# A change to a kernel

A Trainium2 kernel in Tile. Each change is traced through the code before it is run; then its result is given, and at the end why.

## The inputs

From the reference program:

~~~python
D_MODEL = 1024
BATCH = 1
SEQ = 1024
DEPTH = 1
CHUNK = 64
Q_BLOCK = 128
NORM_EPS = 1e-6
GDN_HEADS = 4
GDN_HEAD_DIM = 128
GDN_WIDTH = GDN_HEADS * GDN_HEAD_DIM
CONV_WIDTH = 4
MLA_HEADS = 8
MLA_NOPE_DIM = 64
MLA_ROPE_DIM = 32
MLA_V_DIM = 64
MLA_Q_RANK = 256
MLA_KV_RANK = 128
MLA_WIDTH = MLA_HEADS * MLA_V_DIM
ROPE_THETA = 10000.0
MIX_WIDTH = GDN_WIDTH + MLA_WIDTH
D_FF = 4 * D_MODEL
IN_SIZES = (GDN_WIDTH, GDN_WIDTH, GDN_WIDTH, GDN_WIDTH, GDN_HEADS, GDN_HEADS,
            MLA_Q_RANK, MLA_KV_RANK, MLA_ROPE_DIM)
IN_WIDTH = 4 * GDN_WIDTH + 2 * GDN_HEADS + MLA_Q_RANK + MLA_KV_RANK + MLA_ROPE_DIM
CONV_WIDTH_2 = 512
CONV_GROUPS = 8
CONV_TAPS = 3
N_HEADS = 8
HEAD_DIM = 64
ATTN_WIDTH = N_HEADS * HEAD_DIM
D_FF_2 = 4 * D_MODEL
N_MOD = 6
EPS = 1e-6
IN_COLS = 3 * CONV_WIDTH_2 + 3 * ATTN_WIDTH + 2 * D_MODEL
_drawn_inputs = setup_inputs
def setup_inputs(seed=0):
    out = dict(first_inputs(seed))
    for name, value in second_inputs(seed + 1).items():
        if name != "x":
            out[name + "_2"] = value
    return out
def setup_inputs(seed=0):
    import zlib
    import numpy as np
    out = dict(_drawn_inputs(seed))
    spreads = {}
    factors = {'q_norm': 3.555,
     'b_ada_2': 5.437,
     'g_post_mix_2': 4.236,
     'g_pre_mlp_2': 4.196,
     'g_post_mlp_2': 4.137}
    for name, (base, spread) in spreads.items():
        noise = np.random.default_rng([zlib.crc32(name.encode()), seed]).standard_normal(out[name].shape)
        drawn = base * np.exp(spread * noise) if base else spread * noise
        out[name] = __import__('jax').numpy.asarray(drawn.astype(out[name].dtype))
    for name, factor in factors.items():
        out[name] = (out[name] * factor).astype(out[name].dtype)
    return out
~~~

## The kernel

This version passes the check below. Parts that the changes do not touch are left out, as marked.

~~~python
import numpy as np
from contextlib import ExitStack, contextmanager
import concourse.bass as bass
import concourse.tile as tile
from concourse import mybir
from concourse._compat import with_exitstack
F32 = mybir.dt.float32
F32R = mybir.dt.float32r
I32 = mybir.dt.int32
AF = mybir.ActivationFunctionType
ALU = mybir.AluOpType
AX = mybir.AxisListType
PSUM = bass.MemoryType.PSUM
DRAM = bass.MemoryType.DRAM
P = 128
S = 1024
D = 1024
NT = S // P
KT = D // P
EPS = 1e-6
LEVELS = (1, 2, 4, 8, 16, 32, 64)
C_ID = 0
C_ONE = 128
C_LE = 256
C_GT = 384
C_ST = 512
C_LV = 640
C_FR = C_LV + 128 * len(LEVELS)
C_END = C_FR + 16
R_PRE1, R_FFN1, R_PRE2, R_MLP2 = 0, 8, 16, 24
R_QN, R_KVN, R_CW1, R_CW2, R_C, R_END = 32, 34, 35, 83, 95, 103
def constants():
    i = np.arange(P)
    c = np.zeros((P, C_END), np.float32)
    c[:, C_ID:C_ID + P] = i[:, None] == i[None, :]
    c[:, C_ONE:C_ONE + P] = 1.0
    c[:, C_LE:C_LE + P] = i[:, None] <= i[None, :]
    c[:, C_GT:C_GT + P] = i[:, None] > i[None, :]
    c[:, C_ST:C_ST + P] = i[:, None] < i[None, :]
    for n, s in enumerate(LEVELS):
        j, k = i[:, None], i[None, :]
        c[:, C_LV + n * P:C_LV + (n + 1) * P] = (
            (j // (2 * s) == k // (2 * s)) & (j % (2 * s) < s) & (k % (2 * s) >= s))
    c[:, C_FR:] = np.float32(10000.0) ** (-np.arange(0, 32, 2, dtype=np.float32) / np.float32(32))
    return c
def r32(ap):
    return ap.bitcast(F32)
@with_exitstack
def tile_two_blocks(ctx: ExitStack, tc: tile.TileContext, I, out, stop_at=None, dbg=None):
    nc = tc.nc
    PE, ACT, DVE, POOL, SP = nc.tensor, nc.scalar, nc.vector, nc.gpsimd, nc.sync
    dbg = dbg or {}
    mark = dbg.get("mark", lambda label: None)
    const = ctx.enter_context(tc.tile_pool(name="const", bufs=1))
    sm = ctx.enter_context(tc.tile_pool(name="sm", bufs=4))
    wp = ctx.enter_context(tc.tile_pool(name="wp", bufs=2))
    dr = ctx.enter_context(tc.tile_pool(name="dr", bufs=1, space=DRAM))
    ps = {}
    @contextmanager
    def banks(**sizes):
        with ExitStack() as es:
            for nm, n in sizes.items():
                ps[nm] = es.enter_context(tc.tile_pool(name="ps_" + nm, bufs=n, space=PSUM, reuse_waits="tile"))
            yield
    def sbuf(name, bufs):
        return tc.tile_pool(name=name, bufs=bufs, reuse_waits="tile")
    def interleave(*streams):
        live = [[0.0, n, g, float(total)] for n, (g, total) in enumerate(streams)]
        while live:
            live.sort(key=lambda e: e[:2])
            e = live[0]
            try:
                e[0] += next(e[2]) / e[3]
            except StopIteration:
                live.pop(0)
    def scratch(name, shape):
        return dr.tile(list(shape), F32, name=name)
    x_dr = [scratch(f"xres{i}", (S, D)) for i in range(3)]
    qkv_dr = scratch("qkv_dr", (1536, S))
    gate_dr = scratch("gate_dr", (S, 512))
    mq_dr = [scratch(f"mq{i}", (8, 96, S)) for i in range(2)]
    mk_dr = [scratch(f"mk{i}", (512, S)) for i in range(2)]
    mr_dr = [scratch(f"mr{i}", (32, S)) for i in range(2)]
    mv_dr = [scratch(f"mv{i}", (S, 512)) for i in range(2)]
    sq_dr = [scratch(f"sq{i}", (512, S)) for i in range(2)]
    sk_dr = [scratch(f"sk{i}", (512, S)) for i in range(2)]
    sv_dr = [scratch(f"sv{i}", (S, 512)) for i in range(2)]
    yc_dr = [scratch(f"yc{i}", (512, S)) for i in range(2)]
    so_dr = [scratch(f"so{i}", (512, S)) for i in range(2)]
    sig_dr = scratch("sig", (2 * D, S))
    mod_dr = scratch("mod", (6, D))
    mrg_dr = [scratch(f"mrg{i}", (D, S)) for i in range(2)]
    mix_dr = [scratch(f"mix{i}", (D, S)) for i in range(2)]
    def mm_tile(n=512, name="mm"):
        t = ps["mm"].tile([P, 512], F32, name=name, tag="mm")
        return t[:, :n]
    def tr_tile(name="tr"):
        return ps["tr"].tile([P, 512], F32, name=name, tag="tr")
    def mm3(ps, parts):
        n, last = 0, 3 * len(parts) - 1
        for lh, ll, rh, rl in parts:
            for l, r in ((lh, rh), (lh, rl), (ll, rh)):
                PE.matmul(ps, l, r, start=n == 0, stop=n == last)
                n += 1
    def split(hi, lo, src, scale=None):
        if scale is None:
            ACT.copy(hi, src)
            DVE.tensor_tensor(out=lo, in0=src, in1=r32(hi), op=ALU.subtract)
        else:
            ACT.activation(hi, src, AF.Identity, scale=scale)
            DVE.scalar_tensor_tensor(out=lo, in0=src, scalar=scale, in1=r32(hi), op0=ALU.mult, op1=ALU.subtract)
    def load_w(src, a, n):
        raw = wp.tile([P, 2112], F32, name="w_raw", tag="w_raw", bufs=1)[:, :a * n]
        wh = wp.tile([P, 2112], F32R, name="w_hi", tag="w_hi")[:, :a * n]
        wl = wp.tile([P, 2112], F32R, name="w_lo", tag="w_lo")[:, :a * n]
        v = lambda t: t.rearrange("p (a n) -> p a n", a=a)
        SP.dma_start(v(raw), src)
        split(wh, wl, raw)
        return v(wh), v(wl)
    def w_cols(w, c0, n):
        return load_w(w[:, c0:c0 + n].rearrange("(k p) n -> p k n", p=P), w.shape[0] // P, n)
    def rsqrt(ssq, scale, eps, n=1, name="rs"):
        v = sm.tile([P, n], F32, name=name + "v")
        r = sm.tile([P, n], F32, name=name + "r")
        a = sm.tile([P, n], F32, name=name + "a")
        o = sm.tile([P, n], F32, name=name + "o")
        DVE.tensor_scalar(v, ssq, float(scale), float(eps), ALU.mult, ALU.add)
        ACT.activation(r, v, AF.Ln)
        ACT.activation(r, r, AF.Exp, scale=-0.5)
        DVE.scalar_tensor_tensor(out=a, in0=v, scalar=-0.5, in1=r, op0=ALU.mult, op1=ALU.mult)
        DVE.tensor_tensor(out=a, in0=a, in1=r, op=ALU.mult)
        DVE.scalar_tensor_tensor(out=o, in0=a, scalar=1.5, in1=r, op0=ALU.add, op1=ALU.mult)
        return o
    def log1pexp_nabs(t, src):
        ACT.activation(t, src, AF.Abs)
        ACT.activation(t, t, AF.Exp, scale=-1.0)
        ACT.activation(t, t, AF.Ln, bias=1.0)
    def sigmoid(t, src):
        log1pexp_nabs(t, src)
        DVE.scalar_tensor_tensor(out=t, in0=src, scalar=0.0, in1=t, op0=ALU.min, op1=ALU.subtract)
        ACT.activation(t, t, AF.Exp)
    def bcast_row(dst, vec, n):
        SP.dma_start(dst, vec.rearrange("(o n) -> o n", o=1).broadcast_to([P, n]))
    cst = const.tile([P, C_LE], F32, name="cst")
# ... lines 145 to 147 left out
    vec = const.tile([P, R_END], F32, name="vec")
    def col(r):
        return vec[:, r:r + 1]
    with sbuf("setup", 1) as st, banks(tr=1):
        rows = st.tile([R_END, P], F32, name="rows")
        for r, nm, k in ((R_PRE1, "mix_pre_norm", 8), (R_FFN1, "ffn_pre_norm", 8), (R_PRE2, "g_pre_mix_2", 8),
                         (R_MLP2, "g_pre_mlp_2", 8), (R_QN, "q_norm", 2), (R_KVN, "kv_norm", 1), (R_C, "c_2", 8)):
            SP.dma_start(rows[r:r + k, :], I[nm][0].rearrange("(k p) -> k p", p=P))
        SP.dma_start(rows[R_CW1:R_CW1 + 48, :], I["conv_w"][0].rearrange("t (i p) -> (t i) p", p=P))
        SP.dma_start(rows[R_CW2:R_CW2 + 12, :], I["conv_w_2"][0].rearrange("t (i p) -> (t i) p", p=P))
        pt = tr_tile()
        PE.transpose(pt[:, :R_END], rows, ident[:R_END, :R_END])
        ACT.copy(vec, pt[:, :R_END])
    def norm_to_hT(t, xt, xn, hh, hl, g0, bias=None, tmp_pool=None):
        tok = slice(t * P, (t + 1) * P)
        ssq = sm.tile([P, 1], F32, name="nssq")
        ACT.activation(xn, xt, AF.Square, accum_out=ssq)
        rs = rsqrt(ssq, 1.0 / D, EPS, name="nrs")
        POOL.tensor_scalar(xn, xt, rs, 1.0, ALU.mult, ALU.mult)
        for g in range(2):
            pt = tr_tile()
            for j in range(4):
                PE.transpose(pt[:, j * P:(j + 1) * P], xn[:, (4 * g + j) * P:(4 * g + j + 1) * P], ident)
            if bias is None:
                for j in range(4):
                    k = 4 * g + j
                    split(hh[:, k, tok], hl[:, k, tok], pt[:, j * P:(j + 1) * P], scale=g0[:, k:k + 1])
            else:
                tm = tmp_pool.tile([P, 4, P], F32, name="hmod", bufs=1)
                for j in range(4):
                    k = 4 * g + j
                    ACT.activation(tm[:, j, :], pt[:, j * P:(j + 1) * P], AF.Identity,
                                   scale=g0[:, k:k + 1], bias=bias[:, k:k + 1])
                ks = slice(4 * g, 4 * g + 4)
                POOL.tensor_scalar(hh[:, ks, tok], tm, 1.0, 1.0, ALU.mult, ALU.mult)
                DVE.tensor_tensor(out=hl[:, ks, tok], in0=tm, in1=r32(hh[:, ks, tok]), op=ALU.subtract)
    def new_hT(pool):
        return (pool.tile([P, KT, S], F32R, name="h_hi"), pool.tile([P, KT, S], F32R, name="h_lo"))
    def tok_major(ps, t, h, w):
        tok = slice(t * P, (t + 1) * P)
        mm3(ps, [(h[0][:, k, tok], h[1][:, k, tok], w[0][:, k, :], w[1][:, k, :]) for k in range(w[0].shape[1])])
    def feat_major(ps, c0, sl, h, w):
        mm3(ps, [(w[0][:, k, c0:c0 + P], w[1][:, k, c0:c0 + P], h[0][:, k, sl], h[1][:, k, sl])
                 for k in range(w[0].shape[1])])
    def block1_projections():
        with sbuf("hT1", 1) as hp, sbuf("pa", 2) as pa, sbuf("pa1", 1) as p1, banks(mm=5, tr=3):
            h = new_hT(hp)
            mark("proj.rot")
            fr = p1.tile([P, 16], F32, name="freq")
            SP.dma_start(fr, I["cst"][:, C_FR:C_FR + 16])
            posi = p1.tile([P, NT], I32, name="posi")
            SP.dma_start(posi, I["positions"][0].rearrange("(t p) -> p t", p=P))
            posf = p1.tile([P, NT], F32, name="posf")
            DVE.tensor_copy(posf, posi)
            ang = p1.tile([P, NT, 2, 16], F32, name="ang")
            kk = p1.tile([P, NT, 2, 16], F32, name="angk")
            cs = p1.tile([P, NT, 4, 16], F32, name="cs")
# ... lines 205 to 207 left out
            MAGIC = 12582912.0
            INV2PI = 0.15915494309189535
            DVE.tensor_scalar(kk[:, :, 0, :], ang[:, :, 0, :], INV2PI, 0.25, ALU.mult, ALU.add)
            DVE.tensor_scalar(kk[:, :, 1, :], ang[:, :, 1, :], INV2PI, None, ALU.mult)
            DVE.tensor_scalar(kk, kk, MAGIC, None, ALU.add)
# ... lines 213 to 216 left out
            PIF = 3.1415925
# ... lines 218 to 224 left out
            csF = p1.tile([P, S], F32, name="csF")
# ... lines 226 to 230 left out
            gnorm = p1.tile([P, P], F32, name="gnorm")
            bcast_row(gnorm, I["gdn_out_norm"][0], P)
            dtb = p1.tile([P, 4], F32, name="dtb")
            bcast_row(dtb, I["dt_bias"][0], 4)
            nega = p1.tile([P, 4], F32, name="nega")
# ... lines 236 to 242 left out
            gab = p1.tile([P, NT, 8], F32, name="gab")
            cqT = [p1.tile([P, 2, S], F32R, name=f"cqT{i}") for i in range(2)]
            ckT = [p1.tile([P, S], F32R, name=f"ckT{i}") for i in range(2)]
            def norm_in(t):
                xt = pa.tile([P, D], F32, name="xt")
                SP.dma_start(xt, I["x"][0][t * P:(t + 1) * P, :])
                xn = pa.tile([P, D], F32, name="xn", bufs=1)
                norm_to_hT(t, xt, xn, h[0], h[1], vec[:, R_PRE1:R_PRE1 + 8])
            def low_rank(t):
# ... lines 252 to 256 left out
                junk = pa.tile([P, 256], F32, name="cjunk", bufs=1)
                ssq = sm.tile([P, 2], F32, name="cssq")
# ... lines 259 to 261 left out
                cn = pa.tile([P, 416], F32, name="cqn")
# ... lines 263 to 265 left out
                tk = pa.tile([P, 32], F32, name="krtmp")
# ... lines 267 to 271 left out
            def low_rank_T(t, cn):
# ... lines 273 to 280 left out
                krT = [pa.tile([32, P], F32R, name=f"krT{i}") for i in range(2)]
# ... lines 282 to 293 left out
            za = p1.tile([P, NT, 4], F32, name="za")
            tl = p1.tile([P, NT, 4], F32, name="tl")
# ... lines 296 to 302 left out
            def w_tiles():
                return (wp.tile([P, 2112], F32, name="w_raw", tag="w_raw", bufs=1),
                        wp.tile([P, 2112], F32R, name="w_hi", tag="w_hi"),
                        wp.tile([P, 2112], F32R, name="w_lo", tag="w_lo"))
            def q_up():
# ... lines 308 to 317 left out
                for hd in range(8):
                    for sl in halves:
                        ps = mm_tile()
                        mm3(ps, [(qh[:, k, hd, :], ql[:, k, hd, :], cqT[0][:, k, sl], cqT[1][:, k, sl]) for k in range(2)])
                        oh = pa.tile([P, 512], F32R, name="koh")[:96]
                        ol = pa.tile([P, 512], F32R, name="kol")[:96]
                        split(oh[:64], ol[:64], ps[:64])
                        t1 = pa.tile([P, 512], F32, name="qt1", bufs=1)
                        t2 = pa.tile([P, 512], F32, name="qt2", bufs=1)
# ... lines 327 to 333 left out
            def spill2(dst, rows, cols, ps):
                oh = pa.tile([P, 512], F32R, name="koh")
                ol = pa.tile([P, 512], F32R, name="kol")
                split(oh, ol, ps)
                SP.dma_start(dst[0][rows, cols], r32(oh))
                SP.dma_start(dst[1][rows, cols], r32(ol))
# ... lines 340 to 360 left out
            def gate(c):
                w = w_cols(w_in, 1536 + 256 * c, 256)
                for t in range(NT):
                    ps = mm_tile(256)
                    tok_major(ps, t, h, w)
                    sg = pa.tile([P, 256], F32, name="gsig")
                    sigmoid(sg, ps)
                    DVE.tensor_tensor(out=sg, in0=sg, in1=ps, op=ALU.mult)
                    s3 = sg.rearrange("p (a b) -> p a b", a=2)
                    POOL.tensor_tensor(out=s3, in0=s3, in1=gnorm.unsqueeze(1).to_broadcast([P, 2, P]), op=ALU.mult)
                    SP.dma_start(gate_dr[t * P:(t + 1) * P, c * 256:(c + 1) * 256], sg)
                    yield 2.6
# ... lines 373 to 375 left out
            for sb in (2, 3, 0, 1, 4, 5):
                w = w_cols(w_in, 256 * sb, 256)
                for j in range(2):
                    i = 2 * sb + j
                    xp = pa.tile([P, 3 + S], F32, name="xpad", bufs=1)
# ... lines 381 to 385 left out
                    ac = pa.tile([P, S], F32, name="cacc")
# ... lines 387 to 390 left out
                    tm = pa.tile([P, S], F32, name="ctmp")
# ... lines 392 to 394 left out
    def gdn(gp, g1):
        cm = g1.tile([P, C_FR - C_LE], F32, name="gmask")
        SP.dma_start(cm, I["cst"][:, C_LE:C_FR])
        LE = cm[:, 0:P]
        GT = cm[:, P:2 * P]
        ST = cm[:, 2 * P:3 * P]
        LV = [cm[:, (3 + n) * P:(4 + n) * P] for n in range(len(LEVELS))]
        def s4(v, sl):
            return v[:, sl].unsqueeze(2).to_broadcast([P, sl.stop - sl.start, P])
        def b4(m, sl):
            return m.unsqueeze(1).to_broadcast([P, sl.stop - sl.start, P])
        PAIRS = (slice(0, 2), slice(2, 4))
        ALL = slice(0, 4)
        def tl(name, bufs=1):
            return gp.tile([P, 4, P], F32, name=name, bufs=bufs)
        def pst():
            return ps["g"].tile([P, 4, P], F32, name="gps", tag="g")
        def pairs(mm, ev):
            p = pst()
            for sl in PAIRS:
                for hd in range(sl.start, sl.stop):
                    mm(p[:, hd, :], hd)
                ev(p[:, sl, :], sl)
        def mm(lhs, rhs, ev):
            pairs(lambda o, hd: PE.matmul(o, lhs[:, hd, :], rhs[:, hd, :], start=True, stop=True), ev)
        def tp(src, ev):
            pairs(lambda o, hd: PE.transpose(o, src[:, hd, :], ident), ev)
        def to(dst, eng=ACT):
            if eng is ACT:
                return lambda p, sl: ACT.copy(dst[:, sl, :], p)
            return lambda p, sl: DVE.tensor_copy(dst[:, sl, :], p)
        def times(dst, fac, eng=DVE):
            return lambda p, sl: eng.tensor_tensor(out=dst[:, sl, :], in0=p, in1=fac(sl), op=ALU.mult)
        def minus(dst):
            return lambda p, sl: DVE.tensor_tensor(out=dst[:, sl, :], in0=dst[:, sl, :], in1=p, op=ALU.subtract)
        state = g1.tile([P, 4, P], F32, name="state")
        POOL.memset(state, 0.0)
        qkv_v = qkv_dr.rearrange("(a h d) s -> a d h s", a=3, h=4)
        def chunk(c):
# ... lines 434 to 452 left out
            ex = sm.tile([P, 12], F32, name="gexp")
# ... lines 454 to 483 left out
            PT = tl("g_PT" + pc)
            mm(knT, qT, times(PT, lambda sl: dts[:, sl]))
            yield 0.9
            AT = tl("g_AT" + pc)
            mm(knT, kbT, times(AT, lambda sl: dts[:, sl]))
            yield 0.9
            XT = tl("g_XT" + pc)
# ... lines 491 to 495 left out
            X = tl("g_a" + pc)
            tp(XT, to(X))
            yield 0.3
            for n in range(1, len(LEVELS)):
                As = tl("g_As" + pc, 2)
                POOL.tensor_tensor(out=As, in0=AT, in1=b4(LV[n], ALL), op=ALU.mult)
                Z = tl("g_b" + pc)
# ... lines 503 to 516 left out
            def vnew(o, hd):
                PE.matmul(o, XT[:, hd, :], vb[:, hd, :], start=True, stop=False)
                PE.matmul(o, wT[:, hd, :], state[:, hd, :], start=False, stop=True)
# ... lines 520 to 525 left out
                def upd(p, sl):
                    for hd in range(sl.start, sl.stop):
                        DVE.scalar_tensor_tensor(out=state[:, hd, :], in0=state[:, hd, :], scalar=egl[:, hd:hd + 1],
                                                 in1=p[:, hd - sl.start, :], op0=ALU.mult, op1=ALU.add)
# ... lines 530 to 535 left out
            c1 = sm.tile([P, 4], F32, name="gc1")
# ... lines 537 to 539 left out
            om = sm.tile([P, 4], F32, name="gom")
# ... lines 541 to 548 left out
            mh = gp.tile([P, 4, P], F32R, name="g_mh", bufs=1)
            ml = gp.tile([P, 4, P], F32R, name="g_ml", bufs=1)
# ... lines 551 to 554 left out
        live, nxt, done = [], 0, {}
# ... lines 556 to 567 left out
    def attend(pool, prob, nb, v, vcol, oh, ol):
        po = ps["po"].tile([64, P], F32, name="po", tag="po")
        for g in range(0, nb, 4):
# ... lines 571 to 574 left out
            th = pool.tile([P, 512], F32R, name="pTh")
            tlo = pool.tile([P, 512], F32R, name="pTl")
# ... lines 577 to 584 left out
    def score_tiles(n):
        return [(c0, min(c0 + 512, n), ps["sc"].tile([P, 512], F32, name="sc", tag="sc")) for c0 in range(0, n, 512)]
    def mla(mp):
        scale = float(np.float32(96.0) ** np.float32(-0.5))
        pend = None
        for hd in range(8):
            q = [mp.tile([96, S], F32R, name=f"mq{i}_s") for i in range(2)]
            k = [mp.tile([96, S], F32R, name=f"mk{i}_s") for i in range(2)]
# ... lines 593 to 596 left out
            if hd % 2 == 0:
                v = [mp.tile([P, NT, P], F32R, name=f"mv{i}_s", bufs=1) for i in range(2)]
                for i in range(2):
                    SP.dma_start(r32(v[i]), mv_dr[i][:, hd * 64:(hd + 2) * 64].rearrange("(t p) n -> p t n", p=P))
            for b in range(NT):
                if b % 4 == 0:
                    oh = mp.tile([64, 512], F32R, name="moh", bufs=1)
                    ol = mp.tile([64, 512], F32R, name="mol", bufs=1)
# ... lines 605 to 607 left out
                mx = sm.tile([P, 2], F32, name="mmx")
                sme = sm.tile([P, 2], F32, name="msum")
                p = mp.tile([P, S], F32, name="mp_s")
                for j, (c0, c1, t) in enumerate(sc):
                    mm3(t[:, :c1 - c0], [(q[0][:, qs], q[1][:, qs], k[0][:, c0:c1], k[1][:, c0:c1])])
                    if c1 == n:
                        DVE.memset(t[0:64, c1 - c0 - 64:c1 - c0], -3e38)
                    DVE.tensor_reduce(out=mx[:, j:j + 1], in_=t[:, :c1 - c0], axis=AX.X, op=ALU.max)
                if len(sc) == 2:
                    DVE.tensor_tensor(out=mx[:, 0:1], in0=mx[:, 0:1], in1=mx[:, 1:2], op=ALU.max)
                DVE.tensor_scalar(mx[:, 0:1], mx[:, 0:1], -scale, None, ALU.mult)
                for j, (c0, c1, t) in enumerate(sc):
                    ACT.activation(p[:, c0:c1], t[:, :c1 - c0], AF.Exp, bias=mx[:, 0:1], scale=scale,
                                   accum_out=sme[:, j:j + 1])
                if len(sc) == 2:
                    DVE.tensor_tensor(out=sme[:, 0:1], in0=sme[:, 0:1], in1=sme[:, 1:2], op=ALU.add)
                DVE.reciprocal(sme[:, 0:1], sme[:, 0:1])
                POOL.tensor_scalar(p[:, :n], p[:, :n], sme[:, 0:1], 1.0, ALU.mult, ALU.mult)
                yield 0.16 * (b + 1)
                if pend:
                    yield pend()
                def tail(p=p, b=b, hd=hd, v=v, oh=oh, ol=ol):
                    bb = slice((b % 4) * P, (b % 4 + 1) * P)
                    attend(mp, p, b + 1, v, slice((hd % 2) * 64, (hd % 2) * 64 + 64), oh[:, bb], ol[:, bb])
                    if b % 4 == 3:
                        for i, o in enumerate((oh, ol)):
                            SP.dma_start(mix_dr[i][512 + hd * 64:512 + (hd + 1) * 64, (b // 4) * 512:(b // 4 + 1) * 512], r32(o))
                    return 0.24 * (b + 1)
                pend = tail
        yield pend()
    def epilogue(t, y, gbc, ep, xsrc, xdst, nxt):
        tok = slice(t * P, (t + 1) * P)
        xt = ep.tile([P, D], F32, name="xt")
        SP.dma_start(xt, xsrc[tok, :])
        xn = ep.tile([P, D], F32, name="xn", bufs=1)
        ssq = sm.tile([P, 1], F32, name="essq")
        ACT.activation(xn, y, AF.Square, accum_out=ssq)
        rs = rsqrt(ssq, 1.0 / D, EPS, name="ers")
        DVE.scalar_tensor_tensor(out=y, in0=y, scalar=rs, in1=gbc, op0=ALU.mult, op1=ALU.mult)
        POOL.tensor_tensor(out=xt, in0=xt, in1=y, op=ALU.add)
        SP.dma_start(xdst[tok, :], xt)
        if nxt is not None:
            nxt(t, xt, xn)
    def out_projection(w, src, y, mxp, after):
        for half in range(2):
            ms = []
            for tt in range(4):
                tok = slice((4 * half + tt) * P, (4 * half + tt + 1) * P)
                m = [mxp.tile([P, KT, P], F32R, name=f"mixT{i}") for i in range(2)]
                for i in range(2):
                    SP.dma_start(r32(m[i]), src[i][:, tok].rearrange("(k p) s -> p k s", p=P))
                ms.append(m)
            for c in range(4):
                ws = w_cols(w, 256 * c, 256)
                for tt in range(4):
                    ps = mm_tile(256)
                    tok_major(ps, 0, ms[tt], ws)
                    ACT.copy(y[:, 4 * half + tt, 256 * c:256 * (c + 1)], ps)
            for tt in range(4):
                after(4 * half + tt)
    def ffn(h, w_up, w_dn, y, fp, after, side=lambda c: None):
        NC = w_up.shape[1] // 256
        fs, ws = {}, {}
        def up(c, half):
            sl = slice(half * 512, half * 512 + 512)
            if c not in fs:
                ws[c] = w_cols(w_up, 256 * c, 256)
                fs[c] = [fp.tile([P, 2, S], F32R, name=f"f{i}") for i in range(2)]
            f = fs[c]
            for j in range(2):
                ps = mm_tile()
                feat_major(ps, j * P, sl, h, ws[c])
                r = fp.tile([P, 512], F32, name="f_r", bufs=1)
                ACT.activation(r, ps, AF.Relu)
                ACT.activation(f[0][:, j, sl], r, AF.Square)
                DVE.tensor_tensor(out=r, in0=r, in1=r, op=ALU.mult)
                DVE.tensor_tensor(out=f[1][:, j, sl], in0=r, in1=r32(f[0][:, j, sl]), op=ALU.subtract)
        dws = {}
        def down(c, half):
            if c not in dws:
                dws[c] = load_w(w_dn[256 * c:256 * (c + 1), :].rearrange("(k p) n -> p k n", p=P), 2, D)
            w, f = dws[c], fs[c]
            for t in range(4 * half, 4 * half + 4):
                tok = slice(t * P, (t + 1) * P)
                for n in range(2):
                    ns = slice(512 * n, 512 * n + 512)
                    ps = mm_tile()
                    mm3(ps, [(f[0][:, j, tok], f[1][:, j, tok], w[0][:, j, ns], w[1][:, j, ns]) for j in range(2)])
                    if c == 0:
                        ACT.copy(y[:, t, ns], ps)
                    else:
                        DVE.tensor_tensor(out=y[:, t, ns], in0=y[:, t, ns], in1=ps, op=ALU.add)
        up(0, 0), up(1, 0), up(0, 1), up(1, 1)
        for c in range(NC):
            side(c)
            if c + 2 < NC:
                down(c, 0), down(c, 1)
                up(c + 2, 0), up(c + 2, 1)
        for half in range(2):
            down(NC - 2, half)
            down(NC - 1, half)
            for t in range(4 * half, 4 * half + 4):
                after(t)
    def modulation_piece(i, pool):
        raw = pool.tile([P, KT, P], F32, name="ada_raw")
        SP.dma_start(raw, I["w_ada_2"][0][:, P * i:P * (i + 1)].rearrange("(k p) n -> p k n", p=P))
        acc = pool.tile([P, P], F32, name="ada_acc")
        bro = pool.tile([1, P], F32, name="ada_b", bufs=1)
        SP.dma_start(bro, I["b_ada_2"][0:1, P * i:P * (i + 1)])
        DVE.tensor_scalar(acc, raw[:, 0, :], col(R_C), None, ALU.mult)
        for k in range(1, KT):
            DVE.scalar_tensor_tensor(out=acc, in0=raw[:, k, :], scalar=col(R_C + k), in1=acc, op0=ALU.mult, op1=ALU.add)
        p = mm_tile(P)
        PE.matmul(p[0:1, :], ones[:, 0:1], acc, start=True, stop=True)
        DVE.tensor_tensor(out=bro, in0=bro, in1=p[0:1, :], op=ALU.add)
        SP.dma_start(mod_dr[i // 8:i // 8 + 1, (i % 8) * P:(i % 8) * P + P], bro)
    def modulation_columns(pool):
        rows = pool.tile([48, P], F32, name="mod_rows", bufs=1)
        SP.dma_start(rows, mod_dr.rearrange("m (k p) -> (m k) p", p=P))
        pt = tr_tile()
        PE.transpose(pt[:, :48], rows, ident[:48, :48])
        ACT.copy(mod, pt[:, :48])
        for a, r, m in ((0, R_PRE2, 1), (1, R_MLP2, 4)):
            DVE.scalar_tensor_tensor(out=amod[:, a * 8:a * 8 + 8], in0=mod[:, m * 8:m * 8 + 8], scalar=1.0,
                                     in1=vec[:, r:r + 8], op0=ALU.add, op1=ALU.mult)
    def gated_gain(dst, tmp, m, g):
        bcast_row(dst, mod_dr[m], D)
        bcast_row(tmp, g, D)
        POOL.tensor_tensor(out=dst, in0=dst, in1=tmp, op=ALU.mult)
    halves2 = (slice(0, 512), slice(512, 1024))
    def store2(dst, rows, cols, hi, lo):
        SP.dma_start(dst[0][rows, cols], r32(hi))
        SP.dma_start(dst[1][rows, cols], r32(lo))
    def block2_conv_qkv(h, w_in, pb):
        def slab(c0, fn):
            w = w_cols(w_in, c0, 256)
            for j in range(2):
                for sl in halves2:
                    p = mm_tile()
                    feat_major(p, j * P, sl, h, w)
                    fn(j, sl, p)
        mark("conv2")
        for pr in range(2):
            u = [pb.tile([P, S], F32, name=f"c_u{j}", bufs=1) for j in range(2)]
            v = [pb.tile([P, S + 2], F32, name=f"c_v{j}", bufs=1) for j in range(2)]
            ac = [pb.tile([P, S], F32, name=f"c_a{j}", bufs=1) for j in range(2)]
            slab(1024 + 256 * pr, lambda j, sl, p: ACT.copy(u[j][:, sl], p))
            for j in range(2):
                POOL.memset(v[j][:, 0:2], 0.0)
            slab(512 + 256 * pr, lambda j, sl, p: DVE.tensor_tensor(
                out=v[j][:, 2 + sl.start:2 + sl.stop], in0=u[j][:, sl], in1=p, op=ALU.mult))
            for j in range(2):
                i = 2 * pr + j
                DVE.tensor_scalar(ac[j], v[j][:, 0:S], col(R_CW2 + i), None, ALU.mult)
                for k in range(1, 3):
                    DVE.scalar_tensor_tensor(out=ac[j], in0=v[j][:, k:k + S], scalar=col(R_CW2 + 4 * k + i), in1=ac[j],
                                             op0=ALU.mult, op1=ALU.add)
            def gated(j, sl, p):
                DVE.tensor_tensor(out=ac[j][:, sl], in0=ac[j][:, sl], in1=p, op=ALU.mult)
                oh = pb.tile([P, 512], F32R, name="b_hi")
                ol = pb.tile([P, 512], F32R, name="b_lo")
                split(oh, ol, ac[j][:, sl])
                store2(yc_dr, slice((2 * pr + j) * P, (2 * pr + j + 1) * P), sl, oh, ol)
            slab(256 * pr, gated)
        mark("qkv2")
        for dst, c0, scale in ((sq_dr, 1536, 0.125), (sk_dr, 2048, None)):
            for pr in range(2):
                def qk(j, sl, p):
                    oh = pb.tile([P, 512], F32R, name="b_hi")
                    ol = pb.tile([P, 512], F32R, name="b_lo")
                    split(oh, ol, p, scale=scale)
                    store2(dst, slice((2 * pr + j) * P, (2 * pr + j + 1) * P), sl, oh, ol)
                slab(c0 + 256 * pr, qk)
        for c in range(2):
            w = w_cols(w_in, 2560 + 256 * c, 256)
            for t in range(NT):
                p = mm_tile(256)
                tok_major(p, t, h, w)
                oh = pb.tile([P, 512], F32R, name="b_hi")[:, :256]
                ol = pb.tile([P, 512], F32R, name="b_lo")[:, :256]
                split(oh, ol, p)
                store2(sv_dr, slice(t * P, (t + 1) * P), slice(256 * c, 256 * (c + 1)), oh, ol)
    def gates2(h, w_in, pb):
        for s8 in range(8):
            w = w_cols(w_in, 3072 + 256 * s8, 256)
            for j in range(2):
                for sl in halves2:
                    p = mm_tile()
                    feat_major(p, j * P, sl, h, w)
                    sg = pb.tile([P, 512], F32, name="b_sig")
                    sigmoid(sg, p)
                    r = 256 * s8 + j * P
                    SP.dma_start(sig_dr[r:r + P, sl], sg)
                    yield 5.2
    def stick_breaking(sp):
        one = ones[:, 0:1]
        pend = None
        for hd in range(8):
            rows = slice(hd * 64, (hd + 1) * 64)
            kt = sp.tile([P, S], F32R, name="s_k")
            qh = sp.tile([P, S], F32R, name="s_qh")
            ql = sp.tile([P, S], F32R, name="s_ql")
# ... lines 810 to 814 left out
            if hd % 2 == 0:
                v = [sp.tile([P, NT, P], F32R, name=f"s_v{i}", bufs=1) for i in range(2)]
                for i in range(2):
                    SP.dma_start(r32(v[i]), sv_dr[i][:, hd * 64:(hd + 2) * 64].rearrange("(t p) n -> p t n", p=P))
            for b in range(NT):
                if b % 4 == 0:
                    oh = sp.tile([64, 512], F32R, name="s_oh", bufs=1)
                    ol = sp.tile([64, 512], F32R, name="s_ol", bufs=1)
# ... lines 823 to 825 left out
                t = sp.tile([P, S], F32, name="s_t")
                R = sp.tile([P, S], F32, name="s_R", bufs=3)
# ... lines 828 to 841 left out
                a = sp.tile([P, S], F32, name="s_a")
# ... lines 843 to 850 left out
                def tail(a=a, b=b, hd=hd, v=v, oh=oh, ol=ol):
                    bb = slice((b % 4) * P, (b % 4 + 1) * P)
                    attend(sp, a, b + 1, v, slice((hd % 2) * 64, (hd % 2) * 64 + 64), oh[:, bb], ol[:, bb])
                    if b % 4 == 3:
                        store2(so_dr, slice(hd * 64, (hd + 1) * 64), slice((b // 4) * 512, (b // 4 + 1) * 512), oh, ol)
                    return 0.24 * (b + 1)
                pend = tail
        yield pend()
    def merge(wc, wa, mg):
        yc = [mg.tile([P, 4, S], F32R, name=f"m_yc{i}", bufs=1) for i in range(2)]
        so = [mg.tile([P, 4, S], F32R, name=f"m_so{i}", bufs=1) for i in range(2)]
# ... lines 862 to 865 left out
        for n in range(2):
            w1 = w_cols(wc, 512 * n, 512)
            w2 = w_cols(wa, 512 * n, 512)
            for j in range(4):
                r = 512 * n + j * P
                for sl in halves2:
                    sg = [mg.tile([P, 512], F32, name=f"m_sg{i}") for i in range(2)]
# ... lines 873 to 876 left out
                    DVE.tensor_tensor(out=sg[0], in0=sg[0], in1=p1, op=ALU.mult)
                    p2 = mm_tile()
                    feat_major(p2, j * P, sl, so, w2)
                    DVE.tensor_tensor(out=sg[1], in0=sg[1], in1=p2, op=ALU.mult)
                    POOL.tensor_tensor(out=sg[0], in0=sg[0], in1=sg[1], op=ALU.add)
                    oh = mg.tile([P, 512], F32R, name="m_hi")
                    ol = mg.tile([P, 512], F32R, name="m_lo")
                    split(oh, ol, sg[0])
                    store2(mrg_dr, slice(r, r + P), sl, oh, ol)
    la = const.tile([P, NT, 4], F32, name="la")
    beta = const.tile([P, NT, 4], F32, name="beta")
    mod = const.tile([P, 48], F32, name="mod")
    amod = const.tile([P, 16], F32, name="amod")
    block1_projections()
    with sbuf("g1", 1) as g1, sbuf("gp", 1) as gp, sbuf("mp", 2) as mp, banks(g=3, sc=3, tr=1, po=1):
        mark("gdnmla")
        interleave((gdn(gp, g1), 190), (mla(mp), 116))
    w_in2 = I["w_in_2"][0]
    with sbuf("hT", 1) as hp:
        h = new_hT(hp)
        with banks(mm=6, tr=2):
            with sbuf("yp", 1) as yp, sbuf("ep", 2) as ep:
                y = yp.tile([P, NT, D], F32, name="y")
                gb = ep.tile([P, D], F32, name="gpost", bufs=1)
                bcast_row(gb, I["mix_post_norm"][0], D)
                mark("wout1")
                with sbuf("mx", 4) as mxp:
                    out_projection(I["w_out"][0], mix_dr, y, mxp, lambda t: epilogue(
                        t, y[:, t, :], gb, ep, I["x"][0], x_dr[0],
                        lambda t, xt, xn: norm_to_hT(t, xt, xn, h[0], h[1], vec[:, R_FFN1:R_FFN1 + 8])))
                mark("ffn1")
                with sbuf("fp", 2) as fp:
                    gf = ep.tile([P, D], F32, name="gpost", bufs=1)
                    bcast_row(gf, I["ffn_post_norm"][0], D)
                    def side(c):
                        for i in range(4 * c, 4 * c + 4):
                            if i < 48:
                                modulation_piece(i, fp)
                        if c == 12:
                            modulation_columns(fp)
                    ffn(h, I["w_up"][0], I["w_down"][0], y, fp, lambda t: epilogue(
                        t, y[:, t, :], gf, ep, x_dr[0], x_dr[1],
                        lambda t, xt, xn: norm_to_hT(t, xt, xn, h[0], h[1], amod[:, 0:8], bias=mod[:, 0:8], tmp_pool=ep)),
                        side)
            with sbuf("pb", 2) as pb:
                block2_conv_qkv(h, w_in2, pb)
        with sbuf("pg", 2) as pg, sbuf("sp", 2) as sp, banks(mm=2, sc=4, tr=1, po=1):
            mark("sba")
            interleave((stick_breaking(sp), 100), (gates2(h, w_in2, pg), 166))
    with banks(mm=6, tr=2):
        with sbuf("mg", 2) as mg:
            mark("merge")
            merge(I["w_proj_conv_2"][0], I["w_proj_attn_2"][0], mg)
        with sbuf("hT2", 1) as hp, sbuf("yp2", 1) as yp, sbuf("ep2", 2) as ep:
            h = new_hT(hp)
            y = yp.tile([P, NT, D], F32, name="y")
            gb = ep.tile([P, D], F32, name="gpost", bufs=1)
            gt = ep.tile([P, D], F32, name="xn", bufs=1)
            gated_gain(gb, gt, 2, I["g_post_mix_2"][0])
            mark("wout2")
            with sbuf("mx2", 4) as mxp:
                out_projection(I["w_out_2"][0], mrg_dr, y, mxp, lambda t: epilogue(
                    t, y[:, t, :], gb, ep, x_dr[1], x_dr[2],
                    lambda t, xt, xn: norm_to_hT(t, xt, xn, h[0], h[1], amod[:, 8:16], bias=mod[:, 24:32], tmp_pool=ep)))
            mark("ffn2")
            with sbuf("fp2", 2) as fp:
                gf = ep.tile([P, D], F32, name="gpost", bufs=1)
                gt = ep.tile([P, D], F32, name="xn", bufs=1)
                gated_gain(gf, gt, 5, I["g_post_mlp_2"][0])
                ffn(h, I["w_mlp_in_2"][0], I["w_mlp_out_2"][0], y, fp, lambda t: epilogue(
                    t, y[:, t, :], gf, ep, x_dr[2], out[0], None))
_INS = ["x", "positions", "mix_pre_norm", "w_in", "conv_w", "a_log", "dt_bias", "gdn_out_norm", "q_norm", "w_q_up",
        "kv_norm", "w_kv_up", "w_out", "mix_post_norm", "ffn_pre_norm", "w_up", "w_down", "ffn_post_norm", "c_2",
        "w_ada_2", "b_ada_2", "g_pre_mix_2", "g_post_mix_2", "g_pre_mlp_2", "g_post_mlp_2", "w_in_2", "conv_w_2",
        "w_proj_conv_2", "w_proj_attn_2", "w_out_2", "w_mlp_in_2", "w_mlp_out_2"]
def kernel(**inputs):
    import concourse.bacc as _bacc
    from concourse.bass_utils import run_bass_kernel_spmd as _run
    nc = _bacc.Bacc("TRN2", target_bir_lowering=False, num_devices=1)
    arrays, aps = {}, {}
    for name in _INS:
        a = np.ascontiguousarray(inputs[name])
        arrays[f"in_{name}"] = a
        aps[name] = nc.dram_tensor(f"in_{name}", a.shape, mybir.dt.from_np(a.dtype), kind="ExternalInput").ap()
    arrays["in_cst"] = constants()
    aps["cst"] = nc.dram_tensor("in_cst", arrays["in_cst"].shape, F32, kind="ExternalInput").ap()
    out = nc.dram_tensor("out_0", (1, S, D), F32, kind="ExternalOutput").ap()
    with tile.TileContext(nc) as tc:
        tile_two_blocks(tc, aps, out)
    r = _run(nc, [arrays], core_ids=[0])
    return r.results[0]["out_0"]
~~~

## The check

Each version is built for the chip and then run in the instruction-level simulator with its race detector on. The run must end, and the outputs must be finite and agree with the reference within bounds. A version can fail by a data race, a semaphore race, a deadlock, NaN or inf, wrong values, a read of memory that it has not written, or a refusal by the build. The simulator fills memory that was never written with NaN and refuses most reads of bytes that still belong to an earlier tile. Tile gives a tile its slot at its first write; tiles of one tag take their slots in the order in which the code first writes them, while other ready work may be reordered; a deadlock over slots is found when the kernel is built.

## Change 1, to the kernel above

~~~diff
--- before.py
+++ after.py
@@ -27,6 +27,7 @@
 C_LV = 640
 C_FR = C_LV + 128 * len(LEVELS)
 C_END = C_FR + 16
+FSLOTS = 3
 R_PRE1, R_FFN1, R_PRE2, R_MLP2 = 0, 8, 16, 24
 R_QN, R_KVN, R_CW1, R_CW2, R_C, R_END = 32, 34, 35, 83, 95, 103
 def constants():
@@ -69,6 +70,7 @@
         while live:
             live.sort(key=lambda e: e[:2])
             e = live[0]
+            mark(f"stream{e[1]}")
             try:
                 e[0] += next(e[2]) / e[3]
             except StopIteration:
@@ -89,6 +91,7 @@
     so_dr = [scratch(f"so{i}", (512, S)) for i in range(2)]
     sig_dr = scratch("sig", (2 * D, S))
     mod_dr = scratch("mod", (6, D))
+    mod_raw = scratch("mod_raw", (6, D))
     mrg_dr = [scratch(f"mrg{i}", (D, S)) for i in range(2)]
     mix_dr = [scratch(f"mix{i}", (D, S)) for i in range(2)]
     def mm_tile(n=512, name="mm"):
@@ -173,7 +176,7 @@
                     k = 4 * g + j
                     split(hh[:, k, tok], hl[:, k, tok], pt[:, j * P:(j + 1) * P], scale=g0[:, k:k + 1])
             else:
-                tm = tmp_pool.tile([P, 4, P], F32, name="hmod", bufs=1)
+                tm = tmp_pool.tile([P, 4, P], F32, name="hmod")
                 for j in range(4):
                     k = 4 * g + j
                     ACT.activation(tm[:, j, :], pt[:, j * P:(j + 1) * P], AF.Identity,
@@ -639,7 +642,7 @@
         tok = slice(t * P, (t + 1) * P)
         xt = ep.tile([P, D], F32, name="xt")
         SP.dma_start(xt, xsrc[tok, :])
-        xn = ep.tile([P, D], F32, name="xn", bufs=1)
+        xn = ep.tile([P, D], F32, name="xn")
         ssq = sm.tile([P, 1], F32, name="essq")
         ACT.activation(xn, y, AF.Square, accum_out=ssq)
         rs = rsqrt(ssq, 1.0 / D, EPS, name="ers")
@@ -667,28 +670,26 @@
                 after(4 * half + tt)
     def ffn(h, w_up, w_dn, y, fp, after, side=lambda c: None):
         NC = w_up.shape[1] // 256
-        fs, ws = {}, {}
+        fs, uw, dw = {}, {}, {}
         def up(c, half):
             sl = slice(half * 512, half * 512 + 512)
-            if c not in fs:
-                ws[c] = w_cols(w_up, 256 * c, 256)
-                fs[c] = [fp.tile([P, 2, S], F32R, name=f"f{i}") for i in range(2)]
-            f = fs[c]
+            if c not in uw:
+                uw[c] = w_cols(w_up, 256 * c, 256)
+            f = fs[c, half] = [fp.tile([P, 2, 512], F32R, name=f"f{i}", bufs=FSLOTS) for i in range(2)]
             for j in range(2):
                 ps = mm_tile()
-                feat_major(ps, j * P, sl, h, ws[c])
-                r = fp.tile([P, 512], F32, name="f_r", bufs=1)
+                feat_major(ps, j * P, sl, h, uw[c])
+                r = fp.tile([P, 512], F32, name="f_r")
                 ACT.activation(r, ps, AF.Relu)
-                ACT.activation(f[0][:, j, sl], r, AF.Square)
+                ACT.activation(f[0][:, j], r, AF.Square)
                 DVE.tensor_tensor(out=r, in0=r, in1=r, op=ALU.mult)
-                DVE.tensor_tensor(out=f[1][:, j, sl], in0=r, in1=r32(f[0][:, j, sl]), op=ALU.subtract)
-        dws = {}
+                DVE.tensor_tensor(out=f[1][:, j], in0=r, in1=r32(f[0][:, j]), op=ALU.subtract)
         def down(c, half):
-            if c not in dws:
-                dws[c] = load_w(w_dn[256 * c:256 * (c + 1), :].rearrange("(k p) n -> p k n", p=P), 2, D)
-            w, f = dws[c], fs[c]
-            for t in range(4 * half, 4 * half + 4):
-                tok = slice(t * P, (t + 1) * P)
+            if c not in dw:
+                dw[c] = load_w(w_dn[256 * c:256 * (c + 1), :].rearrange("(k p) n -> p k n", p=P), 2, D)
+            w, f = dw[c], fs.pop((c, half))
+            for tt in range(4):
+                t, tok = 4 * half + tt, slice(tt * P, (tt + 1) * P)
                 for n in range(2):
                     ns = slice(512 * n, 512 * n + 512)
                     ps = mm_tile()
@@ -697,33 +698,41 @@
                         ACT.copy(y[:, t, ns], ps)
                     else:
                         DVE.tensor_tensor(out=y[:, t, ns], in0=y[:, t, ns], in1=ps, op=ALU.add)
-        up(0, 0), up(1, 0), up(0, 1), up(1, 1)
-        for c in range(NC):
-            side(c)
-            if c + 2 < NC:
-                down(c, 0), down(c, 1)
-                up(c + 2, 0), up(c + 2, 1)
-        for half in range(2):
-            down(NC - 2, half)
-            down(NC - 1, half)
-            for t in range(4 * half, 4 * half + 4):
-                after(t)
-    def modulation_piece(i, pool):
-        raw = pool.tile([P, KT, P], F32, name="ada_raw")
-        SP.dma_start(raw, I["w_ada_2"][0][:, P * i:P * (i + 1)].rearrange("(k p) n -> p k n", p=P))
-        acc = pool.tile([P, P], F32, name="ada_acc")
-        bro = pool.tile([1, P], F32, name="ada_b", bufs=1)
-        SP.dma_start(bro, I["b_ada_2"][0:1, P * i:P * (i + 1)])
-        DVE.tensor_scalar(acc, raw[:, 0, :], col(R_C), None, ALU.mult)
-        for k in range(1, KT):
-            DVE.scalar_tensor_tensor(out=acc, in0=raw[:, k, :], scalar=col(R_C + k), in1=acc, op0=ALU.mult, op1=ALU.add)
-        p = mm_tile(P)
+        up(0, 0), up(1, 0), up(0, 1), down(0, 0), up(1, 1), down(0, 1)
+        for c in range(2, NC - 1):
+            side(c - 2)
+            up(c, 0), down(c - 1, 0), up(c, 1), down(c - 1, 1)
+        c = NC - 1
+        up(c, 0), down(c - 1, 0), up(c, 1), down(c, 0)
+        for t in range(4):
+            after(t)
+        down(c - 1, 1), down(c, 1)
+        for t in range(4, 8):
+            after(t)
+    def modulation_acc(i, pool):
+        acc = pool.tile([P, 512], F32, name="ada_acc")
+        for q in range(4):
+            raw = pool.tile([P, KT, P], F32, name="ada_raw")
+            c0 = 512 * i + P * q
+            SP.dma_start(raw, I["w_ada_2"][0][:, c0:c0 + P].rearrange("(k p) n -> p k n", p=P))
+            a = acc[:, P * q:P * (q + 1)]
+            DVE.tensor_scalar(a, raw[:, 0, :], col(R_C), None, ALU.mult)
+            for k in range(1, KT):
+                DVE.scalar_tensor_tensor(out=a, in0=raw[:, k, :], scalar=col(R_C + k), in1=a, op0=ALU.mult, op1=ALU.add)
+        return acc
+    def modulation_sum(i, acc, pool):
+        row = pool.tile([P, 512], F32, name="f_r")[0:1, :]
+        p = mm_tile()
         PE.matmul(p[0:1, :], ones[:, 0:1], acc, start=True, stop=True)
-        DVE.tensor_tensor(out=bro, in0=bro, in1=p[0:1, :], op=ALU.add)
-        SP.dma_start(mod_dr[i // 8:i // 8 + 1, (i % 8) * P:(i % 8) * P + P], bro)
+        ACT.copy(row, p[0:1, :])
+        SP.dma_start(mod_raw[i // 2:i // 2 + 1, (i % 2) * 512:(i % 2) * 512 + 512], row)
     def modulation_columns(pool):
-        rows = pool.tile([48, P], F32, name="mod_rows", bufs=1)
-        SP.dma_start(rows, mod_dr.rearrange("m (k p) -> (m k) p", p=P))
+        both = pool.tile([P, 512], F32, name="ada_acc")
+        rows, bro = both[:48, 0:P], both[:48, P:2 * P]
+        SP.dma_start(rows, mod_raw.rearrange("m (k p) -> (m k) p", p=P))
+        SP.dma_start(bro, I["b_ada_2"][0].rearrange("(k p) -> k p", p=P))
+        DVE.tensor_tensor(out=rows, in0=rows, in1=bro, op=ALU.add)
+        SP.dma_start(mod_dr.rearrange("m (k p) -> (m k) p", p=P), rows)
         pt = tr_tile()
         PE.transpose(pt[:, :48], rows, ident[:48, :48])
         ACT.copy(mod, pt[:, :48])
@@ -739,23 +748,27 @@
         SP.dma_start(dst[0][rows, cols], r32(hi))
         SP.dma_start(dst[1][rows, cols], r32(lo))
     def block2_conv_qkv(h, w_in, pb):
+        def part(w, sl, fn):
+            for j in range(2):
+                p = mm_tile()
+                feat_major(p, j * P, sl, h, w)
+                fn(j, sl, p)
         def slab(c0, fn):
             w = w_cols(w_in, c0, 256)
-            for j in range(2):
-                for sl in halves2:
-                    p = mm_tile()
-                    feat_major(p, j * P, sl, h, w)
-                    fn(j, sl, p)
+            for sl in halves2:
+                part(w, sl, fn)
         mark("conv2")
         for pr in range(2):
             u = [pb.tile([P, S], F32, name=f"c_u{j}", bufs=1) for j in range(2)]
             v = [pb.tile([P, S + 2], F32, name=f"c_v{j}", bufs=1) for j in range(2)]
             ac = [pb.tile([P, S], F32, name=f"c_a{j}", bufs=1) for j in range(2)]
-            slab(1024 + 256 * pr, lambda j, sl, p: ACT.copy(u[j][:, sl], p))
             for j in range(2):
                 POOL.memset(v[j][:, 0:2], 0.0)
-            slab(512 + 256 * pr, lambda j, sl, p: DVE.tensor_tensor(
-                out=v[j][:, 2 + sl.start:2 + sl.stop], in0=u[j][:, sl], in1=p, op=ALU.mult))
+            wu, wc = w_cols(w_in, 1024 + 256 * pr, 256), w_cols(w_in, 512 + 256 * pr, 256)
+            for sl in halves2:
+                part(wu, sl, lambda j, sl, p: ACT.copy(u[j][:, sl], p))
+                part(wc, sl, lambda j, sl, p: DVE.tensor_tensor(
+                    out=v[j][:, 2 + sl.start:2 + sl.stop], in0=u[j][:, sl], in1=p, op=ALU.mult))
             for j in range(2):
                 i = 2 * pr + j
                 DVE.tensor_scalar(ac[j], v[j][:, 0:S], col(R_CW2 + i), None, ALU.mult)
@@ -908,10 +921,12 @@
                 with sbuf("fp", 2) as fp:
                     gf = ep.tile([P, D], F32, name="gpost", bufs=1)
                     bcast_row(gf, I["ffn_post_norm"][0], D)
+                    pend = {}
                     def side(c):
-                        for i in range(4 * c, 4 * c + 4):
-                            if i < 48:
-                                modulation_piece(i, fp)
+                        if c < 12:
+                            pend[c] = modulation_acc(c, fp)
+                        if c - 1 in pend:
+                            modulation_sum(c - 1, pend.pop(c - 1), fp)
                         if c == 12:
                             modulation_columns(fp)
                     ffn(h, I["w_up"][0], I["w_down"][0], y, fp, lambda t: epilogue(
@@ -931,7 +946,7 @@
             h = new_hT(hp)
             y = yp.tile([P, NT, D], F32, name="y")
             gb = ep.tile([P, D], F32, name="gpost", bufs=1)
-            gt = ep.tile([P, D], F32, name="xn", bufs=1)
+            gt = ep.tile([P, D], F32, name="xn")
             gated_gain(gb, gt, 2, I["g_post_mix_2"][0])
             mark("wout2")
             with sbuf("mx2", 4) as mxp:
@@ -941,7 +956,7 @@
             mark("ffn2")
             with sbuf("fp2", 2) as fp:
                 gf = ep.tile([P, D], F32, name="gpost", bufs=1)
-                gt = ep.tile([P, D], F32, name="xn", bufs=1)
+                gt = ep.tile([P, D], F32, name="xn")
                 gated_gain(gf, gt, 5, I["g_post_mlp_2"][0])
                 ffn(h, I["w_mlp_in_2"][0], I["w_mlp_out_2"][0], y, fp, lambda t: epilogue(
                     t, y[:, t, :], gf, ep, x_dr[2], out[0], None))
@@ -961,7 +976,7 @@
     arrays["in_cst"] = constants()
     aps["cst"] = nc.dram_tensor("in_cst", arrays["in_cst"].shape, F32, kind="ExternalInput").ap()
     out = nc.dram_tensor("out_0", (1, S, D), F32, kind="ExternalOutput").ap()
-    with tile.TileContext(nc) as tc:
+    with tile.TileContext(nc, schedule_with_timeline_sim=True) as tc:
         tile_two_blocks(tc, aps, out)
     r = _run(nc, [arrays], core_ids=[0])
     return r.results[0]["out_0"]
~~~

### Trace

1. Diff in order.
   - `FSLOTS = 3` is added; `mark(f"stream{e[1]}")` goes into `interleave`.
   - DRAM tile `mod_raw` (6, 1024) is added.
   - Tags `hmod` and `xn` go from one buffer to the pool's two, including both `gt` tiles.
   - `ffn`: f tiles become half-sequence [P,2,512] with three slots per name, weights are held in `uw`/`dw`, `f_r` gets two slots, and the up/down order is new.
   - Modulation is split into `modulation_acc`, `modulation_sum` and `modulation_columns`, using tags `ada_acc`, `ada_raw`, `f_r`, one `mm` bank and `mod_raw`.
   - `block2_conv_qkv`: `part` is added, halves are the outer loop, and `wu` and `wc` are held together.
   - `side` uses `pend`; `TileContext` gets `schedule_with_timeline_sim=True`.

2. `mark` defaults to `lambda label: None`, and `e[1]` is the stream number. This hunk emits no instruction.

3. Do the f slots run out? Each `up` allocates one f0 and one f1; each `down` pops one.
   - Start: (0,0), (1,0), (0,1) fill slots 0, 1, 2. `down(0, 0)` reads slot 0 for the last time before `up(1, 1)` takes it. `down(0, 1)` frees slot 2.
   - c=2: live (1,0) and (1,1). `up(2,0)` takes slot 2, `down(1,0)` frees slot 1, `up(2,1)` takes slot 1, `down(1,1)` frees slot 0.
   - c=8 has the same form: two live, three after the first up, and a down before the second up.
   - c=15: live (14,0) and (14,1); `up(15,0)` makes three, `down(14,0)` frees one, `up(15,1)` takes it. Then `down(15,0)`, `down(14,1)`, `down(15,1)` drain.
   
   Every claim follows, in code order, the last reader of its slot. No circular wait arises.

4. Do the weights, with two slots for `w_hi` and `w_lo`, deadlock?
   - uw0 takes A and uw1 takes B. dw0 takes A after `up(0, 1)`, the last reader of uw0. `up(1,1)` still reads B; `down(0,1)` reads A.
   - c=2: uw2 takes A after `down(0,1)`; dw1 takes B after `up(1,1)`; `up(2,1)` reads A and `down(1,1)` reads B.
   - c=15: uw15 takes A, dw14 takes B, `up(15,1)` reads A, and dw15 takes A afterwards. `down(14,1)` reads B and `down(15,1)` reads A.
   
   No retired weight is read again. The single `w_raw` is consumed by its own split.

5. Are indices and coverage right? `f[0][:, j]` is [P,512], and `down` uses `tok` from `tt*P`, relative to the half, with `t = 4 * half + tt` for y. Chunk 0 copies into y in `down(0,0)` (rows 0–3) and `down(0,1)` (rows 4–7), before any add from chunk 1. Downs (0..14,0) and then (15,0) precede `after(0..3)`; (14,1) and (15,1) precede `after(4..7)`. All sixteen chunks reach both halves.

6. In the first FFN `after(0..3)` rewrites h tokens 0–511 while half 1 is unfinished. Could an `up` still need them? `up(15,0)` is earlier in code, and the last `up(15,1)` reads tokens 512–1023 and is also earlier. The remaining downs read f, weights and y only. The overwrite is a tracked write-after-read.

7. Is the modulation ready when `after(0)` reads `amod` and `mod`? NC is 16, so `range(2, 15)` calls `side(0)` to `side(12)`.
   - side(0): acc 0. side(1): acc 1, sum 0. side(6): acc 6, sum 5. side(11): acc 11, sum 10. side(12): sum 11, then the columns.
   - Columns covered: 12 × 4 × 128 = 6144, which is 6 × 1024. `mod_raw[i // 2, (i % 2)*512]` runs from row 0 to row 5, second half.
   
   All of `mod_raw` is written before the load, and the columns precede `after(0)`.

8. `ada_acc` has two slots. acc 2 needs acc 0's slot, last read by sum 0 in side(1); `both` needs acc 10's slot, last read by sum 10 in side(11). Four `ada_raw` tiles rotate over two slots, each consumed before the next but one. `row` shares `f_r`: its copy needs an acc finished one side earlier plus one matmul, and its only later reader is the store. None of these depends on the following `up`.

9. Operands and unwritten bytes: the matmul is K=128, M=1, N=512, F32 into p[0:1, :], 2048 bytes, exactly one bank, as the Trainium skill's PSUM page limits a matmul output. It starts with `start=True`. `ACT.copy` reads only partition 0; ScalarE may read PSUM. The DMA reads only that SBUF row. `both` is written in columns 0–255 of 48 partitions by two DMAs, and nothing else of it is read. The add has two SBUF inputs, both starting at partition 0. `I["b_ada_2"][0]` has 6144 values, so it becomes 48×128. The bias is added once.

10. `mod_dr` loses its old writers. Who fills it for `gated_gain`? `SP.dma_start(mod_dr.rearrange(...), rows)` comes after the add and writes all 48 rows, well before block 2's tail. DMAs on one queue are not ordered by the queue, as the Trainium skill's DMA page states. Both DRAM buffers are Tile tiles, so the store-to-load waits are generated.

11. `block2_conv_qkv`: `wu` and `wc` fill both weight slots, and nothing loads until both halves end. For each half, `part(wu)` writes u for both j before `part(wc)` multiplies by it. The memset covers v columns 0–1; the halves cover 2–1025. The taps follow both halves. Lambdas are called at once, so their captured names are current.

12. Space at ffn1, in bytes per partition. fp: f 6×4096, `f_r` 2×2048, `ada_raw` 2×4096, `ada_acc` 2×2048 = 40960 (45056 before). ep: xt 8192, xn 8192, gpost 4096, hmod 4096 = 24576 (18432 before). wp is 5×8448 = 42240, h 65536, y 32768. Printed const: cst 1024, vec 416, la and beta 256, mod and amod 256 = 1952. Sum: 208032, against about 212992, so 4960 remain for `sm`. Printed `sm` names are the norm and epilogue groups (10), cssq, gexp, gc1, gom, mmx, msum: 15 × 128 + 256 = 2176 at 32-byte padding. Correction to any claim of certainty: some `sm` tiles lie in omitted lines, so the total cannot be closed. Growth over the passing version is 2048 bytes. About 21 further small names would still fit. Reusing `f_r` and `ada_acc`, together with the smaller f tiles, is what holds the growth that low.

13. Doubled `xn` and `hmod` only add slots; every `xn` allocation in ep and ep2 now has the same count. The second FFN has no modulation tiles, so its fp2 is 28672 and ep2 24576, below the first. The timeline flag selects a scheduling mode; the Trainium skill does not say more, and slot order by tag still holds as traced.

14. Weighing: no ordering, index or coverage fault was found. The riskiest new access is `up(1, 1)` taking the f slot of (0,0), closed by `down(0, 0)` standing before it; the early h overwrite is closed by `up(c, 1)` standing before `after(t)`. The residual risk is a build refusal for space at ffn1, or over the scheduler option. The version is expected to pass.

Verdict before the run: it passes the check (chance of passing: 80 in 100).

### Result

The version passed the check.

## Why change 1 passed

A near version deadlocked:

~~~text
DeadlockException: Deadlock detected!
Tile xt_15031 (needed by I-15032, InstDMACopy from kernel.py::644) is waiting for a slot of tag 'xt' (without tag= or offset=, a tile's tag is its name) of pool 'ep' (bufs=2); all of that tag's slots are held by xt_14921, xt_14976.
Tile w_raw_15565 (needed by I-15568, InstDMACopy from kernel.py::120) is waiting for a slot of tag 'w_raw' (without tag= or offset=, a tile's tag is its name) of pool 'wp' (bufs=1); all of that tag's slots are held by w_raw_14851.
[cut]
~~~

From that version to this one:

~~~diff
--- before.py
+++ after.py
@@ -704,8 +704,8 @@
             up(c, 0), down(c - 1, 0), up(c, 1), down(c - 1, 1)
         c = NC - 1
-        up(c, 0), down(c - 1, 0), down(c, 0)
+        up(c, 0), down(c - 1, 0), up(c, 1), down(c, 0)
         for t in range(4):
             after(t)
-        up(c, 1), down(c - 1, 1), down(c, 1)
+        down(c - 1, 1), down(c, 1)
         for t in range(4, 8):
             after(t)
~~~

The tightest place is the end of `ffn`, where `w_hi` and `w_lo` have two slots each. The chunk-15 up weights (`uw[15]`) hold one and the chunk-14 down weights (`dw[14]`) the other, so `dw[15]` can be split only once one is released. `dw[14]` is needed until `down(c - 1, 1)`, so the release must come from `uw[15]`. In the passing version `up(c, 1)`, its last reader, stands before `down(c, 0)`, where `dw[15]` is loaded.

The near version put `up(c, 1)` after `down(c, 0)` and the four `after(t)`. `dw[15]` then waited for `up(15, 1)`, whose `mm` tiles come behind those of `down(15, 0)` in the code, and these need `dw[15]`. Tiles of one tag are first written in code order, so the cycle closes. That rule is the stated Tile behaviour; the slot counts come from the code.

The message fits. `w_raw_14851` is likely `dw[15]`'s raw tile, held because its split has no output slot; `w_raw_15565` is likely the next load, in `block2_conv_qkv`. `xt_14921` and `xt_14976` are likely those of `after(0)` and `after(1)`, stuck on unfinished `y`, with `xt_15031` behind them. The printed part of the message, which is cut, names neither `w_hi` nor `mm`.

On a chip. No chip run of this version is shown, and a pass in the simulator leaves that open.

The trace in hindsight. One clause of step 14 is false: the early h overwrite by `after(0..3)` covers tokens 0–511, which `up(c, 1)` does not read, so it is `up(c, 0)` standing before `after(t)` that closes it, as step 6 has it. Step 4 decided it: "`up(15,1)` reads A, and dw15 takes A afterwards" is the order whose reversal deadlocked. Step 14 nevertheless put the f slot of (0,0) first rather than this weight slot, and no step tested the `mm` tag order that closes the near version's cycle.

Step 12 recounts to 208032 bytes, with 4960 left and 2176 for the printed `sm` names. It rested on left-out lines for the remaining `sm` tiles; the pass settles that the build found space. The pass also settles step 14's doubt about the `schedule_with_timeline_sim=True` build.

To carry over. When up and down phases that share two weight slots are reordered, list the last reader of each held weight tile and check that it stands in the code before the load that needs its slot, and before any same-tag PSUM tile that depends on that load.
